# A change to a kernel

A Trainium2 kernel in raw Bass. Each change is traced through the code before it is run; then its result is given, and at the end why.

## The inputs

From the reference program:

~~~python
D_MODEL = 1024
BATCH = 1
SEQ = 512
DEPTH = 1
DEC_BATCH = 8
DEC_SEQ = 1
PAST_LEN = 4096
PAGE_SIZE = 128
MIX_WIDTH = D_MODEL
POOL_WIDTH = MIX_WIDTH // 2
POOL_GROUPS = 4
POOL_GROUP_DIM = POOL_WIDTH // POOL_GROUPS
POOL_WINDOWS = (2, 4, 8, 16)
POOL_BUF = max(POOL_WINDOWS) - 1
MLSTM_WIDTH = MIX_WIDTH - POOL_WIDTH
MLSTM_HEADS = 4
MLSTM_HEAD_DIM = MLSTM_WIDTH // MLSTM_HEADS
MLSTM_CHUNK = 64
N_MEM = 256
CA_HEADS = 4
CA_HEAD_DIM = D_MODEL // CA_HEADS
N_GROUPS = 4
EXPERTS_PER_GROUP = 4
N_EXPERTS = N_GROUPS * EXPERTS_PER_GROUP
TOP_K = 2
D_EXPERT = D_MODEL // 4
ALPHA = (2 * DEPTH) ** 0.25
BETA = (8 * DEPTH) ** -0.25
LN_EPS = 1e-5
GATE_OFF = POOL_WIDTH + 4 * MLSTM_WIDTH
IN_COLS = GATE_OFF + 2 * MLSTM_HEADS
kernel_name = "hymba_pool_mlstm_memxattn_hmoe_step"
F32 = jnp.float32
~~~

The reference program's inputs, by name, type and shape:

~~~text
x_prompt: float32 [1, 512, 1024]
x_sample: float32 [8, 1, 1024]
mem_prompt: float32 [1, 256, 1024]
cache_pool: float32 [1, 8, 15, 512]
state_mlstm_C: float32 [1, 8, 4, 128, 128]
state_mlstm_n: float32 [1, 8, 4, 128]
state_mlstm_m: float32 [1, 8, 4]
cache_mem_k: float32 [1, 8, 256, 4, 256]
cache_mem_v: float32 [1, 8, 256, 4, 256]
emb_ln_g: float32 [1024]
emb_ln_b: float32 [1024]
w_in: float32 [1, 1024, 2568]
b_i: float32 [1, 4]
b_f: float32 [1, 4]
pool_w: float32 [1, 4, 128, 128]
pool_scale: float32 [1, 512]
mlstm_norm_g: float32 [1, 512]
w_out: float32 [1, 1024, 1024]
ln1_g: float32 [1, 1024]
ln1_b: float32 [1, 1024]
ca_wq: float32 [1, 1024, 1024]
ca_wk: float32 [1, 1024, 1024]
ca_wv: float32 [1, 1024, 1024]
ca_wo: float32 [1, 1024, 1024]
ln2_g: float32 [1, 1024]
ln2_b: float32 [1, 1024]
w_gr: float32 [1, 1024, 4]
b_gr: float32 [1, 4]
w_er: float32 [1, 1024, 16]
b_er: float32 [1, 16]
w_gate: float32 [1, 16, 1024, 256]
w_up: float32 [1, 16, 1024, 256]
w_down: float32 [1, 16, 256, 1024]
ln3_g: float32 [1, 1024]
ln3_b: float32 [1, 1024]
~~~

## The kernel

This version passes the check below. Parts that the changes do not touch are left out, as marked.

~~~python
import numpy as np
import concourse.bass as bass
from concourse import mybir
from contextlib import ExitStack
F32 = mybir.dt.float32
BF16 = mybir.dt.bfloat16
U32 = mybir.dt.uint32
I32 = mybir.dt.int32
ALU = mybir.AluOpType
ACT = mybir.ActivationFunctionType
AX = mybir.AxisListType.X
D = 1024
NP_, NS = 512, 8
NTOK = NP_ + NS
TR = 128
NT = 5
SAMPLES = 3
START = [0, 128, 256, 512, 384]
# ... lines 19 to 21 left out
KC = D // 128
H, HD = 4, 128
# ... lines 24 to 27 left out
NE, NG, EG = 16, 4, 4
DE = 256
C = 128
# ... lines 31 to 34 left out
FIRST = [0, 4, 8]
# ... lines 36 to 49 left out
NPASS = len(PASS)
NFULL = len(FIRST)
NSORT = NE - NFULL
RELEASE = [max(p for p in range(NPASS) if any(part[0] == n for part in PASS[p])) for n in range(NE)]
KCOL = NPASS - NFULL
LW = 3
ALPHA = 2.0 ** 0.25
# ... lines 57 to 63 stand in the diff
BIG = -3.0e38
NOROW = 4095
def rows_of(t):
    return NS if t == SAMPLES else TR
def constants():
# ... lines 69 to 76 left out
    for g in range(4):
        for j in range(4):
            c[32 * g + j, 340 + j] = 1.0
# ... lines 80 to 86 stand in the diff
            c[lane:lane + count, i] = LOADS[n]
            c[lane:lane + count, i + KCOL + NSORT] = (rank + np.arange(count)) * NE
    i = SORT0 + KCOL
# ... lines 90 to 96 left out
def layer_kernel(nc, a, o):
    (o_xp, o_xs, o_ppool, o_pC, o_pn, o_pm, o_pmk, o_pmv, o_spool, o_sC, o_sn, o_sm) = o
    ctx = ExitStack()
    with ctx:
        def sb(name, shape, dt=F32):
            return ctx.enter_context(nc.sbuf_tensor(name, shape, dt))
        def sem(name):
            return ctx.enter_context(nc.semaphore(name))
# ... lines 105 to 109 left out
        x2_d = dram("x2_d", [NTOK, D])
        mask_d = dram("mask_d", [H, NP_])
# ... lines 112 to 115 left out
        xn = sb("xn", [128, NT, D])
        xT = sb("xT", [128, KC, NTOK])
        wring = sb("wring", [128, WR, KC, 512])
        con = sb("con", [128, COLS])
        gb = sb("gb", [128, 2, D])
# ... lines 121 to 125 left out
        smp = sb("smp", [128, 2560])
        colv = sb("colv", [128, 16])
        gcol = sb("gcol", [128, 32])
        wcol = sb("wcol", [128, NQT, H])
        st = sb("st", [128, 12])
# ... lines 131 to 136 stand in the diff
        hagg = sb("hagg", [128, NT, 2])
        den = sb("den", [128, 2, NQT])
        P = sb("P", [128, 21038])
# ... lines 140 to 142 left out
        ps = [ctx.enter_context(nc.psum_tensor(f"ps{i}", [128, 512], F32)) for i in range(8)]
        RING_A, RING_D, MBANK = ps[0:3], ps[3:6], ps[6:8]
        ident = con[:, 0:128]
        invc = con[:, 256:320].rearrange("p (g c) -> p g c", g=4)
        def view(lo, n, pat=None, **kw):
            v = P[:, lo:lo + n]
            return v.rearrange(pat, **kw) if pat else v
# ... lines 150 to 167 left out
        memn = view(16878, 2048, "p (m d) -> p m d", m=2)
# ... lines 169 to 171 left out
        irow, frow, brow, mrow, trow, zrow = [P[0:4, 16878 + 520 * i:16878 + 520 * (i + 1)] for i in range(6)]
# ... lines 173 to 179 left out
        Er = view(14830, 1024, "p (s m) -> p s m", s=4)
        qb = xT.rearrange("p k c -> p (k c)")[:, 0:4 * D].rearrange("p (s d) -> p s d", d=D)
        paz = view(14830, 2048, "p (m r c) -> p m r c", m=2, r=32)
# ... lines 183 to 189 stand in the diff
        hT = view(12960, 512, "p (s f c) -> p s f c", s=2, f=2)
        sgm = view(13472, 256)
        ysb = view(13728, 3072, "p (s d) -> p s d", s=3)
# ... lines 193 to 215 left out
        Mb16 = sb("Mb16", [TR, NT, NE], BF16)
        dst = sb("dst", [TR, 2, NT], U32)
        tokg = smp[0:TR, 1024:1024 + 2 * LW * NT].rearrange("p (t k w) -> p t k w", t=NT, k=2)
# ... lines 219 to 224 stand in the diff
        sortc = smp[:, 2304:2304 + SORTC]
        lists2 = smp[:, 2400:2400 + LW * KCOL].rearrange("p (n w) -> p n w", w=LW)
        idx2 = smp[:, 2446:2446 + KCOL].bitcast(U32)
        chosen = smp[0:1, 2462:2462 + NSORT].bitcast(I32)
        eps = sb("eps", [128, 1])
        act_full, act_free, dve_full, dve_free = sem("act_full"), sem("act_free"), sem("dve_full"), sem("dve_free")
# ... lines 231 to 249 stand in the diff
        bounce, cq_done, cupd_done = sem("bounce"), sem("cq_done"), sem("cupd_done")
        c_in = [sem(f"c_in{i}") for i in range(2)]
# ... lines 252 to 256 left out
        k_used, v_used = sem("k_used"), sem("v_used")
        nmax_done, inv_done, prob_ready = sem("nmax_done"), sem("inv_done"), sem("prob_ready")
# ... lines 259 to 265 stand in the diff
        xgT_full, xgT_act, xgT_dve = sem("xgT_full"), sem("xgT_act"), sem("xgT_dve")
        gu_full, sgm_ready, hh_ready, y_full = sem("gu_full"), sem("sgm_ready"), sem("hh_ready"), sem("y_full")
        hT_full, hT_ready = sem("hT_full"), sem("hT_ready")
# ... lines 269 to 281 stand in the diff
        block = ctx.enter_context(nc.Block())
        at, used = {}, {}
# ... lines 284 to 300 left out
        entry = lambda p: lists[:, FIRST[p]] if p < NFULL else lists2[:, p - NFULL]
        def entry_landed(p):
            return (idx_in, 16) if p < NFULL else (lists_in[p % 3], 16 * (p // 3))
        kv_src = [a["cache_mem_k"][0, b] for b in range(NS)] + [a["cache_mem_v"][0, b] for b in range(NS)]
        def add_windows(add, g, link):
            src = uT[:, g]
            for j in range(g + 1):
# ... lines 308 to 311 left out
                src = d
            return ins
        @block.tensor
        def _(pe):
            na, nd = [0], [0]
            def bank_a():
                k = na[0]
                na[0] += 1
                if k >= 3:
                    pe.wait_ge(act_free, k - 2)
                return RING_A[k % 3]
            def bank_d():
                k = nd[0]
                nd[0] += 1
                if k >= 3:
                    pe.wait_ge(dve_free, k - 2)
                return RING_D[k % 3]
            mm = nc.tensor.matmul
# ... lines 330 to 337 left out
            def project(name, cts, src=xT, groups=GRP):
                w = use_block(name)
                for ct in cts:
                    for c0, cn in groups:
                        bk = bank_a()
                        last = contract(bk[:, 0:cn], lambda k: w[:, k, ct * 128:ct * 128 + 128],
# ... lines 344 to 361 stand in the diff
                        else:
                            use_block(name)
                    last = mm(bk[:, :], memT[:, k, m * 128:m * 128 + 128], w[:, k, :], start=(k == 0), stop=(k == KC - 1))
                last.then_inc(act_full, 1)
                used[BI[name]] = (act_full, na[0])
                at["memory", name, m] = na[0]
            def transpose_cache():
                pe.wait_ge(cache_in, 16)
# ... lines 370 to 381 left out
            def transpose_x(t, ready, nth=None):
                pe.wait_ge(ready, t + 1 if nth is None else nth + 1)
                n = rows_of(t)
                for q in range(2):
                    bk = bank_a()
                    for k in range(4):
# ... lines 388 to 397 stand in the diff
            transpose_keys(0)
            memory_block("wv0", 1)
# ... lines 400 to 404 left out
            memory_block("wv1", 1)
            transpose_cache()
# ... lines 407 to 412 stand in the diff
                    for g in range(4):
                        k = 2 * g + j
                        last = mm(bk[32 * g:32 * g + 32, 0:cn], wg[:, 8 * k:8 * k + 32], xT[:, k, c0:c0 + cn], start=(j == 0), stop=(j == 1))
# ... lines 416 to 528 left out
            for i, g in enumerate((2, 3, 1, 0)):
                pe.wait_ge(dif_done, i + 1)
                for c0, cn in GRP:
# ... lines 532 to 543 stand in the diff
                    used[BI[name]] = (dve_full, nd[0])
            def rows_samples(names, src):
# ... lines 546 to 556 left out
            banks = []
# ... lines 558 to 685 left out
            def router_rows(t, bk=None):
                n = rows_of(t)
                pe.wait_ge(act_free, at["router", t])
# ... lines 689 to 697 stand in the diff
                        ni = rows_of(i)
# ... lines 699 to 715 stand in the diff
            pe.wait_ge(act_free, contexts_early)
            WC = ("wc0", "wc1")
# ... lines 718 to 723 left out
            pe.wait_ge(act_free, at["x2 rows", 0])
# ... lines 725 to 744 left out
            transpose_x(2, x2_ready)
            pe.wait_ge(act_free, at["x2 rows", 2])
# ... lines 747 to 775 stand in the diff
                pe.wait_ge(xg_in[p % 3], 16 * -(-p // 3))
                for q in range(2):
# ... lines 778 to 780 left out
                    last.then_inc(xgT_full, 1)
# ... lines 782 to 856 left out
        def _(sp):
# ... lines 858 to 868 left out
            def gate_up_load(e, n):
                s = n % WS
                sp.dma_start(gu[s][:, 0], one_expert(gate_w, e)).then_inc(gu_in[s], 16)
# ... lines 872 to 881 stand in the diff
                sp.dma_start(xn[:, t, :], xp[START[t]:START[t] + TR, :]).then_inc(x_in, 16)
            sp.dma_start(xn[0:NS, SAMPLES, :], a["x_sample"][:, 0, :]).then_inc(x_in, 16)
            sp.dma_start(gb[:, 0, :], a["emb_ln_g"].partition_broadcast(128)).then_inc(emb_in, 16)
            sp.dma_start(gb[:, 1, :], a["emb_ln_b"].partition_broadcast(128)).then_inc(emb_in, 16)
            block_load(2)
            sp.dma_start(cache, a["cache_pool"][0].rearrange("b r c -> (b r) c")).then_inc(cache_in, 16)
# ... lines 888 to 977 left out
        def _(act):
            nf = [0]
            steps = [0]
            A = nc.scalar.activation
            def full():
                k = nf[0]
                nf[0] += 1
                act.wait_ge(act_full, k + 1)
                return RING_A[k % 3]
            def link(ins):
# ... lines 988 to 997 stand in the diff
                A(dstn[:, m, hf * 512:hf * 512 + 512], bk[:, :], ACT.Copy).then_inc(act_free, 1)
                act.wait_ge(act_free, nf[0])
                out = (o_pmk if name == "k" else o_pmv)[0, 0].rearrange("(m p) h e -> p m (h e)", p=128)
                act.dma_start(out[:, m, hf * 512:hf * 512 + 512], dstn[:, m, hf * 512:hf * 512 + 512]).then_inc(mk_out if name == "k" else mv_out, 16)
            def take_keys(m):
                for q in range(2):
                    bk = full()
                    A(mkT[:, 4 * q:4 * q + 4, m * 128:m * 128 + 128], bk[:, :].rearrange("p (k c) -> p k c", k=4), ACT.Copy).then_inc(act_free, 1)
# ... lines 1006 to 1049 left out
            def weights(h):
# ... lines 1051 to 1053 left out
                for t in range(NQT):
                    bias = gcol[:, 4 * t + h:4 * t + h + 1]
# ... lines 1056 to 1148 left out
            def route_exp(n):
                r = rt[0:rows_of(n), n, :]
                act.wait_ge(rt_dve, 2 * n + 1)
                A(r[:, 20:24], r[:, 20:24], ACT.Exp, accum_out=r[:, 92:93]).then_inc(rt_act, 1)
                act.wait_ge(rt_dve, 2 * n + 2)
                A(r[:, 93:94], r[:, 93:94], ACT.Exp).then_inc(rt_act, 1)
            def take_sample_context():
                bk = full()
                assert nf[0] == at["sample context"]
                for ec in range(2):
                    src = bk[:, ec * 256:ec * 256 + 132].rearrange("p (h r) -> p h r", h=4)[:, :, 0:32:4]
                    last = A(ctxT.rearrange("p (h e) c -> p h e c", e=2)[:, :, ec, NP_:NTOK], src, ACT.Copy)
# ... lines 1161 to 1167 stand in the diff
            act.wait_ge(kq_done, NS)
            take_x(0)
# ... lines 1170 to 1177 left out
            A(ctxs, MBANK[0][:, 0:CE], ACT.Copy).then_inc(ctx_copied, 1)
            route_exp(1)
            take_sample_context()
            take_sample_rows(cross_rows)
# ... lines 1182 to 1190 stand in the diff
            take_router(4)
            turn_x(4)
# ... lines 1193 to 1195 left out
            def expert_in(p):
                act.wait_ge(xgT_full, 2 * p + 1)
                A(xgT[:, p % 3, 0:4, :], ps[0][:, :].rearrange("p (k c) -> p k c", k=4), ACT.Copy).then_inc(xgT_act, 1)
# ... lines 1199 to 1206 left out
            def expert_out(p):
# ... lines 1208 to 1211 left out
                A(ysb[:, p % 3, 0:512], ps[4][:, :], ACT.Copy, scale=entry(p)[:, 1:2]).then_inc(y_act, 1)
            act.wait_ge(x2_out, 16 * NT)
            for q in range(2):
                act.wait_ge(xgT_full, q + 1)
                last = A(xgT[:, 0, 4 * q:4 * q + 4, :], ps[6 + q][:, :].rearrange("p (k c) -> p k c", k=4), ACT.Copy)
            last.then_inc(xgT_act, 1)
            for p in range(NPASS):
                expert_exp(p)
                if p == 0:
# ... lines 1221 to 1227 stand in the diff
                        expert_in(p + 1)
                    expert_out(p - 1)
# ... lines 1230 to 1259 left out
        def _(dve):
            V = nc.vector
            nf = [0]
            steps = [0]
            def full():
                k = nf[0]
                nf[0] += 1
                dve.wait_ge(dve_full, k + 1)
                return RING_D[k % 3]
            def link(ins):
                steps[0] += 1
                ins.then_inc(dve_step, 1)
                dve.wait_ge(dve_step, steps[0])
            pows = [0]
            def statistics(t, q):
                return V.bn_stats(st_of(t)[:, 6 * q:6 * q + 6], xn[0:rows_of(t), t, q * 512:q * 512 + 512])
            def norm(t, signal, finish=True, first_known=False, meanwhile=None):
                n = rows_of(t)
                x = xn[0:n, t, :]
                if not first_known:
                    statistics(t, 0)
                link(statistics(t, 1))
                pows[0] += 1
                V.bn_aggr(agg[0:n, :], st_of(t)[:, :]).then_inc(var_ready, 1)
                dve.wait_ge(var_ready, pows[0])
                centred = V.scalar_tensor_tensor(x, x, agg[0:n, 0:1], gb[0:n, 0, :], ALU.subtract, ALU.mult)
                if not finish:
                    centred.then_inc(signal, 1)
                    dve.wait_ge(rstd_ready, pows[0])
                    return
                link(centred)
                if meanwhile:
                    meanwhile()
                dve.wait_ge(rstd_ready, pows[0])
                V.scalar_tensor_tensor(x, x, rstd[0:n, t:t + 1], gb[0:n, 1, :], ALU.mult, ALU.add).then_inc(signal, 1)
# ... lines 1295 to 1463 left out
            def take_logits(t):
                bk = full()
                n = rows_of(t)
                V.tensor_copy(rt[0:n, t, 0:20], bk[0:n, 0:20]).then_inc(dve_free, 1)
            def residual(t, signal, between=(), meanwhile=None):
                for q in range(2):
                    if q == 1:
                        for step in between:
                            step()
                    bk = full()
                    x = xn[:, t, q * 512:q * 512 + 512]
                    V.scalar_tensor_tensor(x, x, ALPHA, bk[:, :], ALU.mult, ALU.add).then_inc(dve_free, 1)
                    dve.wait_ge(dve_free, nf[0])
# ... lines 1477 to 1487 stand in the diff
            residual(1, x1_ready)
            bk = full()
# ... lines 1490 to 1492 left out
            dve.wait_ge(dve_free, nf[0])
# ... lines 1494 to 1507 left out
            bk = full()
            for h in range(H):
# ... lines 1510 to 1516 stand in the diff
                s = n % 4
# ... lines 1518 to 1562 left out
            def routing(n):
                rows = rows_of(n)
                r = rt[0:rows, n, :]
                one = {name: r[:, 88 + i:89 + i] for i, name in enumerate(("gmax", "m1", "m2", "acc", "pg", "xx", "first"))}
                return rows, r, one
            def choose(n):
                rows, r, one = routing(n)
                gmax, m1, m2, acc, first = one["gmax"], one["m1"], one["m2"], one["acc"], one["first"]
                g, e16, gx, og, o1, o2, ein = [r[:, lo:hi] for lo, hi in ((0, 4), (4, 20), (20, 24), (24, 28), (28, 32), (32, 36), (36, 40))]
                O1, O2, tmp = [r[:, lo:lo + 16].rearrange("p (g j) -> p g j", g=NG) for lo in (40, 56, 72)]
# ... lines 1573 to 1593 left out
                V.tensor_tensor(Mb16[0:rows, n, :], r[:, 40:56], r[:, 56:72], ALU.add).then_inc(mask_ready, 1)
            def gates(n):
                rows, r, one = routing(n)
                pg, xx = one["pg"], one["xx"]
                g1, g2 = [tokg[0:rows, n, k, 1:2] for k in range(2)]
                dve.wait_ge(rt_act, 2 * n + 2)
                link(V.scalar_tensor_tensor(pg, xx, 1.0, pg, ALU.add, ALU.mult))
# ... lines 1601 to 1607 stand in the diff
                last = V.scalar_tensor_tensor(tmp, bk[0:rows, n * NE:(n + 1) * NE], float(NE), con[0:rows, 320:336], ALU.mult, ALU.add)
# ... lines 1609 to 1618 stand in the diff
                V.tensor_copy(dst[0:rows, :, n], r[:, 89:91]).then_inc(dst_ready, 1)
            dve.wait_ge(gb_in, 64)
            def choose_now(n):
                dve.wait_ge(dve_free, nf[0])
# ... lines 1623 to 1643 stand in the diff
                ncol = KCOL + NSORT
                hit = sort[:, 304:304 + NE * ncol].rearrange("p (c e) -> p c e", e=NE)
                names = sort[:, 752:752 + NE * ncol].rearrange("p (c e) -> p c e", e=NE)
                kcol, row0 = sortc[:, 0:ncol], sortc[:, ncol:ncol + KCOL]
                room, mask = sortc[:, ncol + KCOL:ncol + KCOL + NSORT], sortc[:, ncol + KCOL + NSORT:SORTC]
# ... lines 1649 to 1651 left out
                picked, many = sort[:, 1200:1200 + ncol], sort[:, 1232:1232 + NE]
# ... lines 1653 to 1656 left out
                link(V.tensor_tensor(hit, by_column(rank, ncol), kcol.unsqueeze(2).broadcast_to([128, ncol, NE]), ALU.is_equal))
# ... lines 1658 to 1664 stand in the diff
                V.tensor_tensor(many[:, 0:NSORT], many[:, 0:NSORT], room, ALU.is_gt)
                link(V.tensor_scalar(many[:, NSORT:NE], total[:, 0:12:4], float(C), None, ALU.is_gt))
# ... lines 1667 to 1670 left out
            def expert_in(p):
                dve.wait_ge(xgT_full, 2 * p + 2)
# ... lines 1673 to 1698 left out
            with dve.If(over > 0):
                for i in range(3):
                    dve.wait_ge(y_out[i], 16 * (NPASS // 3))
                with dve.Fori(0, NE * NCH) as n:
# ... lines 1703 to 1714 left out
                    V.tensor_copy(hT[:, 0], ps[6][:, 0:2 * C].rearrange("p (f c) -> p f c", f=2)).then_inc(ov_dve, 1)
                    dve.wait_ge(ov_pe, n * 4 + DONE)
                    V.tensor_scalar(ysb[:, 0, 0:512], ps[4][:, :], list1[:, 1:2], None, ALU.mult).then_inc(ovs, 1)
# ... lines 1718 to 1724 stand in the diff
                centred = y_rows[0:n, t, 0, :]
                if t == SAMPLES:
# ... lines 1727 to 1749 left out
        def _(pool):
            G = nc.gpsimd
            steps = [0]
            def link(ins):
                steps[0] += 1
                ins.then_inc(pool_step, 1)
                pool.wait_ge(pool_step, steps[0])
# ... lines 1757 to 1763 left out
            pool.dma_start(colv[0:4, 8:9], col(a["b_i"][0])).then_inc(small_in, 16)
            pool.dma_start(colv[32:36, 9:10], col(a["b_f"][0])).then_inc(small_in, 16)
            pool.dma_start(colv[0:4, 10:11], col(a["b_gr"][0])).then_inc(small_in, 16)
            pool.dma_start(colv[4:20, 10:11], col(a["b_er"][0])).then_inc(small_in, 16)
            for g in range(4):
                pool.dma_start(colv[:, g:g + 1], col(a["pool_scale"][0, g * 128:g * 128 + 128])).then_inc(small_in, 16)
                pool.dma_start(colv[:, 4 + g:5 + g], col(a["mlstm_norm_g"][0, g * 128:g * 128 + 128])).then_inc(small_in, 16)
# ... lines 1771 to 1776 stand in the diff
                pows[0] += 1
                pool.wait_ge(var_ready, pows[0])
                link(G.tensor_scalar(x, agg[0:n, 1:2], LN_EPS, None, ALU.add))
                G.tensor_tensor(x, x, half[0:n, 0:1], ALU.pow).then_inc(rstd_ready, 1)
# ... lines 1781 to 1783 left out
            pool.dma_start(wg[:, 0:8 * KC].rearrange("p (k c) -> p k c", k=KC), win[:, :, GO:GO + 8]).then_inc(wgr_in, 16)
# ... lines 1785 to 1820 left out
            def update_state(b):
# ... lines 1822 to 1827 left out
                G.tensor_tensor(c, c, k, ALU.add).then_inc(cupd_done, 1)
                pool.wait_ge(cupd_done, b + 1)
                pool.dma_start(o_sC[0, b].rearrange("h v k -> v h k"), c).then_inc(c_store[BUF[b]], 16)
            def window_sums():
                pool.wait_ge(act_free, at["u", 0])
                G.tensor_tensor(sums0, uT[:, 0, PADC:PADC + NP_], uT[:, 0, PADC - 1:PADC + NP_ - 1], ALU.add).then_inc(usum_done, 1)
# ... lines 1834 to 1841 stand in the diff
            pool.wait_ge(snat_ready, 1)
            pool.dma_start(qk_d[:, 0:512], qsn).then_inc(bounce, 16)
            pool.dma_start(qk_d[:, 512:1024], ksn).then_inc(bounce, 16)
# ... lines 1845 to 1853 stand in the diff
            head_rstd(0, TR, NQT)
# ... lines 1855 to 1895 left out
            for b in range(NS):
# ... lines 1897 to 1899 left out
                G.tensor_tensor(x, x, qb[:, b % 4:b % 4 + 1].broadcast_to([128, 2, D]), ALU.mult).then_inc(kq_done, 1)
            pool.wait_ge(sq2_out, 16)
            pool.wait_ge(dve_free, at["probs", 4 * NQT - 1])
            G.memset(paz, 0.0).then_inc(paz_zero, 1)
            for w, second in ((0, 0), (2, NTOK)):
                G.iota(tokg[:, 0:SAMPLES, :, w].bitcast(I32), pattern=[[TR, SAMPLES], [second, 2]], base=0, channel_multiplier=1).then_inc(tok_ready, 1)
# ... lines 1906 to 1911 stand in the diff
                for k in range(2):
                    pool.indirect_dma_start(out=lst_d, out_offset=bass.IndirectOffsetOnAxis(ap=dst[0:m, k, n:n + 1], axis=0),
# ... lines 1914 to 1924 stand in the diff
            def list_load(p):
# ... lines 1926 to 1947 stand in the diff
            for p in range(3, NPASS + 5):
# ... lines 1949 to 1956 left out
            with pool.If(over > 0):
# ... lines 1958 to 1960 left out
                def step(i, done):
# ... lines 1962 to 1965 left out
                with pool.Fori(0, NE * NCH) as n:
                    pool.wait_ge(ov_idx, n * 16 + 16)
                    step(0, ov_turn)
                    pool.indirect_dma_start(out=xg[:, 0, :], out_offset=None, in_=x2_d, bounds_check=NTOK - 1, oob_is_err=False,
                                            in_offset=bass.IndirectOffsetOnAxis(ap=list1[:, 0:1].bitcast(U32), axis=0)).then_inc(ov_x, 16)
# ... lines 1971 to 1995 left out
~~~

## The check

Each version is built for the chip and then run in the instruction-level simulator with its race detector on. The run must end, and the outputs must be finite and agree with the reference within bounds. A version can fail by a data race, a semaphore race, a deadlock, NaN or inf, wrong values, a read of memory that it has not written, or a refusal by the build. The simulator fills memory that was never written with NaN and refuses most reads of bytes that still belong to an earlier tile.

## Change 1, to the kernel above

~~~diff
--- before.py
+++ after.py
@@ -57,7 +57,7 @@
 LN_EPS = 1e-5
 GRP = [(0, 312), (312, 208)]
 HALF = [(0, 256), (256, 256)]
-COLS = 396 + 128
+COLS = 396 + 128 + 5
 SORT0 = COLS
 SORTC = 2 * KCOL + 2 * NSORT + NE
 PADC = 16
@@ -80,7 +80,9 @@
             c[32 * g + 4 + j, 372 + j] = 1.0
         for j in range(20):
             c[32 * g + j, 376 + j] = 1.0
-    c[:, 396:396 + C] = NE * np.arange(C) + FIRST[0]
+    c[:, 396:396 + C] = NE * np.arange(C)
+    for t in range(NT):
+        c[:, 524 + t] = START[t] + np.arange(128) - NOROW
     for p in range(NFULL, NPASS):
         for n, lane, count, rank in PASS[p]:
             i = SORT0 + p - NFULL
@@ -131,6 +133,7 @@
         st_samples = sb("st_samples", [NS, 12])
         st_of = lambda t: st_samples if t == SAMPLES else st
         agg = sb("agg", [128, 2])
+        agg_samples = sb("agg_samples", [NS, 3])
         rstd = sb("rstd", [128, NT])
         half = colv[:, 12:16]
         hst = sb("hst", [128, NT, 6])
@@ -183,7 +186,7 @@
         ctxT = mixT
         xturn = view(9376, NT * D, "p (t k q) -> p t k q", t=NT, k=KC)
         xg = view(6304, 3072, "p (s d) -> p s d", s=3)
-        picks = view(6304, NT * C, "p (t c) -> p t c", t=NT)
+        picks = view(6304, 2 * NT * C, "p (e t c) -> p e t c", e=2, t=NT)
         slots16 = con[:, 396:396 + C]
         xgT = view(9376, 3072, "p (s k c) -> p s k c", s=3, k=KC)
         hrow = view(12448, 512, "p (s f) -> p s f", s=2)
@@ -219,6 +222,7 @@
         lists = smp[0:C, 1056:1056 + LW * NE].rearrange("p (e w) -> p e w", w=LW)
         list1 = smp[0:C, 1106:1106 + LW]
         flag = sb("flag", [1, 1], I32)
+        idx1 = smp[:, 2455:2456].bitcast(U32)
         turn = smp[0:1, 1001:1005]
         part3 = smp[:, 0:2 * NT].rearrange("p (t q) -> p t q", t=NT)
         mean3, square3 = smp[:, 16:16 + NT], smp[:, 24:24 + NT]
@@ -231,19 +235,20 @@
         dve_step, act_step, pool_step = sem("dve_step"), sem("act_step"), sem("pool_step")
         mem_in = [sem(f"mem_in{m}") for m in range(2)]
         wk_in = [sem(f"wk_in{q}") for q in range(3)]
-        con_in, x_in, gb_in, small_in, cache_in = [sem(s) for s in ("con_in", "x_in", "gb_in", "small_in", "cache_in")]
+        ident_in, con_in, x_in, gb_in, small_in, cache_in = [sem(s) for s in ("ident_in", "con_in", "x_in", "gb_in", "small_in", "cache_in")]
         wgr_in, st_in, emb_in = sem("wgr_in"), sem("st_in"), sem("emb_in")
         blk_in = [sem(f"blk_in{i}") for i in range(WR)]
         x0_ready, x1_ready, x2_ready, rows_out = sem("x0_ready"), sem("x1_ready"), sem("x2_ready"), sem("rows_out")
         x3_centred, x3_scaled, last_ready, x_out, half_out = [sem(s) for s in ("x3_centred", "x3_scaled", "last_ready", "x_out", "half_out")]
         var_ready, rstd_ready = sem("var_ready"), sem("rstd_ready")
         out_done, beta_out = sem("out_done"), sem("beta_out")
-        mk_out, mv_out, mask_out = sem("mk_out"), sem("mv_out"), sem("mask_out")
+        mk_out, mv_out = sem("mk_out"), sem("mv_out")
         memset_done = sem("memset_done")
         rows_act, rows_dve = sem("rows_act"), sem("rows_dve")
         mb_full, wexp_done, sel_done = sem("mb_full"), sem("wexp_done"), sem("sel_done")
         c_out, un_out, sn_out = [sem(f"c_out{i}") for i in range(2)], sem("un_out"), sem("sn_out")
         sig_done = sem("sig_done")
+        x2_samples = sem("x2_samples")
         hn_ready, snat_ready = sem("hn_ready"), sem("snat_ready")
         sgate_dif, sgate_exp = sem("sgate_dif"), sem("sgate_exp")
         usum_done, dif_done = sem("usum_done"), sem("dif_done")
@@ -259,7 +264,7 @@
         s_nmax, s_exp, s_prob, paz_zero = sem("s_nmax"), sem("s_exp"), sem("s_prob"), sem("paz_zero")
         x2_out, x2_turned, ctx_copied = sem("x2_out"), sem("x2_turned"), sem("ctx_copied")
         rt_act, rt_dve = sem("rt_act"), sem("rt_dve")
-        mask_ready, dst_ready, lst_zero, lst_out, idx_in = [sem(s) for s in ("mask_ready", "dst_ready", "lst_zero", "lst_out", "idx_in")]
+        mask_ready, dst_ready, lst_zero, lst_out, idx_in, picks_ready = [sem(s) for s in ("mask_ready", "dst_ready", "lst_zero", "lst_out", "idx_in", "picks_ready")]
         xg_in = [sem(f"xg_in{i}") for i in range(3)]
         gu_in = [sem(f"gu_in{i}") for i in range(WS)]
         dn_in = [sem(f"dn_in{i}") for i in range(WS)]
@@ -269,13 +274,13 @@
         y_act, y_dve = sem("y_act"), sem("y_dve")
         y_out = [sem(f"y_out{i}") for i in range(3)]
         sum_full, row_parts = sem("sum_full"), sem("row_parts")
-        sortc_in, chosen_ready, idx2_ready, pick_known = [sem(s) for s in ("sortc_in", "chosen_ready", "idx2_ready", "pick_known")]
+        sortc_in, chosen_ready, idx_ready = [sem(s) for s in ("sortc_in", "chosen_ready", "idx_ready")]
         lists_in = [sem(f"lists_in{i}") for i in range(3)]
         flag_ready, ov_go, ov_turn, ov_back = sem("flag_ready"), sem("ov_go"), sem("ov_turn"), sem("ov_back")
         hsteps, ovs = sem("hsteps"), sem("ovs")
         x3_mean, x3_square, x3_root, x3_rstd = sem("x3_mean"), sem("x3_square"), sem("x3_root"), sem("x3_rstd")
         x3_in = [sem(f"x3_in{t}") for t in range(NT)]
-        xa_ready, tok_ready = sem("xa_ready"), sem("tok_ready")
+        rows_scaled, tok_ready = sem("rows_scaled"), sem("tok_ready")
         ov_w, ov_idx, ov_x, ov_pe, ov_sg, ov_dve, ov_out = [sem(s) for s in ("ov_w", "ov_idx", "ov_x", "ov_pe", "ov_sg", "ov_dve", "ov_out")]
         TURNED, MULTIPLIED, HIDDEN_TURNED, DONE = 1, 2, 3, 4
         COPIED, HIDDEN, HIDDEN_COPIED, SCALED = 1, 2, 3, 4
@@ -344,18 +349,19 @@
                                         lambda k: src[:, k, c0:c0 + cn])
                         last.then_inc(act_full, 1)
                 used[BI[name]] = (act_full, na[0])
-            pe.wait_ge(con_in, 16)
-            for m in range(2):
+            pe.wait_ge(ident_in, 16)
+            def turn_memory(m, banks):
                 pe.wait_ge(mem_in[m], 16)
                 for q in range(2):
-                    bk = bank_a() if q == 0 else bank_d()
                     for k in range(4):
-                        last = nc.tensor.transpose(bk[:, k * 128:k * 128 + 128], memn[:, m, (4 * q + k) * 128:(4 * q + k + 1) * 128], ident)
+                        last = nc.tensor.transpose(banks[q][:, k * 128:k * 128 + 128], memn[:, m, (4 * q + k) * 128:(4 * q + k + 1) * 128], ident)
                     last.then_inc(act_full if q == 0 else dve_full, 1)
-            def memory_block(name, m):
+            def memory_block(name, m, between=None):
                 w = wring[:, 0] if name == "wk0" else use_block(name)
                 bk = bank_a()
                 for k in range(KC):
+                    if k == 5 and between:
+                        between()
                     if name == "wk0" and m == 0 and k % 2 == 0:
                         if k < 6:
                             pe.wait_ge(wk_in[k // 2], 16)
@@ -388,10 +394,14 @@
                         last = nc.tensor.transpose(bk[:, k * n:k * n + n], xn[0:n, t, (4 * q + k) * 128:(4 * q + k + 1) * 128], ident[0:n, 0:n])
                     last.then_inc(act_full, 1)
                 at["x2 rows", t] = na[0]
-            for m in range(2):
-                pe.wait_ge(act_free, m + 1)
-                pe.wait_ge(dve_free, m + 1)
-                memory_block("wk0", m)
+            turn_memory(0, (bank_a(), bank_d()))
+            second = (bank_a(), bank_d())
+            pe.wait_ge(act_free, 1)
+            pe.wait_ge(dve_free, 1)
+            memory_block("wk0", 0, lambda: turn_memory(1, second))
+            pe.wait_ge(act_free, 2)
+            pe.wait_ge(dve_free, 2)
+            memory_block("wk0", 1)
             for m in range(2):
                 memory_block("wk1", m)
             memory_block("wv0", 0)
@@ -407,6 +417,7 @@
             transpose_x(4, x0_ready)
             pe.wait_ge(act_free, na[0])
             pe.wait_ge(wgr_in, 48)
+            pe.wait_ge(con_in, 16)
             for c0, cn in GRP:
                 bk = bank_a()
                 for j in range(2):
@@ -532,12 +543,12 @@
                     bk = bank_a()
                     mm(bk[:, 0:cn], poolw[:, g, :], uT[:, g, PADC + c0:PADC + c0 + cn], start=True, stop=True).then_inc(act_full, 1)
             at["pool"] = na[0]
-            def rows_project(t, names, src, between=None):
+            def rows_project(t, names, src, between=None, step=KC // 2):
                 for name in names:
                     w = use_block(name)
                     bk = bank_d()
                     for k in range(KC):
-                        if k == KC // 2 and between:
+                        if k == step and between:
                             between()
                         last = mm(bk[:, :], src[:, k, START[t]:START[t] + TR], w[:, k, :], start=(k == 0), stop=(k == KC - 1))
                     last.then_inc(dve_full, 1)
@@ -689,9 +700,9 @@
                 bk = bk or bank_d()
                 mm(bk[0:n, 0:20], lgT[:, t % 2, 0:n], con[:, 376:396], start=True, stop=True).then_inc(dve_full, 1)
                 at.setdefault(("router rows", t), nd[0])
-            def count_choices(n):
+            def count_choices(n, bk=None):
                 pe.wait_ge(mask_ready, n + 1)
-                bk = bank_d()
+                bk = bk or bank_d()
                 for t in range(n, n + (2 if n == NT - 1 else 1)):
                     m = rows_of(min(t, NT - 1))
                     for i in range(min(t + 1, NT)):
@@ -699,17 +710,28 @@
                         last = mm(bk[0:m, t * NE:t * NE + NE], (trib if i == t else onesb)[0:ni, 0:m], Mb16[0:ni, i, :],
                                   start=(i == 0), stop=(i == min(t, NT - 1)))
                 last.then_inc(dve_full, 1)
+            ORDER = (0, 1, 2, SAMPLES, 4)
             def pick_rows(t):
                 n = rows_of(t)
-                pe.wait_ge(dst_ready, t + 1)
+                pe.wait_ge(picks_ready, 2 * ORDER.index(t) + 1)
                 pe.wait_ge(x2_turned, t + 1)
                 for q in range(2):
                     if t == 0:
                         mm(ps[6 + q][:, :], ident, con[:, 128:129].broadcast_to([128, 512]), start=True, stop=False)
                     for j in range(4):
-                        last = mm(ps[6 + q][:, j * C:j * C + C], xturn[0:n, t, 4 * q + j, :], picks[0:n, t, :], start=False, stop=(t == NT - 1 and j == 3))
-                    if t == NT - 1:
+                        last = mm(ps[6 + q][:, j * C:j * C + C], xturn[0:n, t, 4 * q + j, :], picks[0:n, 0, t, :], start=False, stop=(t == 4 and j == 3))
+                    if t == 4:
                         last.then_inc(xgT_full, 1)
+            def pick_tokens():
+                pe.wait_ge(picks_ready, 2 * NT)
+                bk = bank_d()
+                for t in range(NT):
+                    n = rows_of(t)
+                    last = mm(bk[:, 0:1], picks[0:n, 1, t, :], con[0:n, 524 + t:525 + t], start=(t == 0), stop=(t == NT - 1))
+                last.then_inc(dve_full, 1)
+            def spare():
+                pe.wait_ge(act_free, na[0] - 2)
+                return RING_A[na[0] % 3]
             def keep_running(bank, n):
                 for _ in range(n):
                     mm(bank[:, 0:336], ident, con[:, 0:336], start=True, stop=True)
@@ -747,29 +769,33 @@
             router(2)
             count_choices(1)
             router_rows(2)
-            rows_project(4, WC[1:2], ctxT, lambda: transpose_x(SAMPLES, x2_ready))
+            counts_bank = bank_d()
+            rows_project(4, WC[1:2], ctxT, lambda: count_choices(2, counts_bank), 6)
             for name in WC:
                 used[BI[name]] = (dve_full, nd[0])
+            transpose_x(SAMPLES, x2_samples, 0)
+            pick_rows(0)
             pe.wait_ge(act_free, na[0])
             router(SAMPLES)
+            pick_rows(1)
             router_rows(SAMPLES)
-            count_choices(2)
-            pick_rows(0)
-            pick_rows(1)
-            transpose_x(4, x2_ready)
+            transpose_x(4, x2_ready, 3)
+            keep_running(spare(), 1)
             pe.wait_ge(act_free, na[0])
             router(4)
             router_rows(4)
             pick_rows(2)
             count_choices(3)
-            keep_running(RING_A[na[0] % 3], 5)
+            keep_running(spare(), 4)
             count_choices(4)
-            pick_rows(3)
+            pick_rows(SAMPLES)
             pick_rows(4)
-            pe.wait_ge(dve_free, nd[0])
+            pick_tokens()
             pe.wait_ge(act_free, na[0])
             GU, YB, HT = ps[2:4], ps[4:6], ps[6:8]
             def turn_rows(p):
+                if p == 1:
+                    pe.wait_ge(dve_free, nd[0])
                 if p > 1:
                     pe.wait_ge(xgT_act, p)
                     pe.wait_ge(xgT_dve, p - 1)
@@ -872,10 +898,12 @@
                 sp.dma_start(gu[s][:, 1], one_expert(up_w, e)).then_inc(gu_in[s], 16)
             def down_load(e, n):
                 sp.dma_start(dn[n % WS], one_expert(down_w, e)).then_inc(dn_in[n % WS], 16)
-            for m in range(2):
+            def memory_load(m):
                 sp.dma_start(memn[:, m, :], a["mem_prompt"][0, m * 128:m * 128 + 128, :]).then_inc(mem_in[m], 16)
+            memory_load(0)
             for q in range(4):
                 sp.dma_start(wring[:, 0, 2 * q:2 * q + 2, :], BLOCKS[0][1][:, 2 * q:2 * q + 2, :]).then_inc(wk_in[q] if q < 3 else blk_in[0], 16)
+            memory_load(1)
             block_load(1)
             xp = a["x_prompt"][0]
             for t in PROMPT:
@@ -988,10 +1016,11 @@
                 steps[0] += 1
                 ins.then_inc(act_step, 1)
                 act.wait_ge(act_step, steps[0])
-            act.dma_start(con[:, :], a["consts"][:, 0:COLS]).then_inc(con_in, 16)
+            act.dma_start(ident, a["consts"][:, 0:128]).then_inc(ident_in, 16)
             for m in range(2):
                 bk = full()
                 A(memT[:, 0:4, m * 128:m * 128 + 128], bk[:, :].rearrange("p (k c) -> p k c", k=4), ACT.Copy).then_inc(act_free, 1)
+            act.dma_start(con[:, 128:COLS], a["consts"][:, 128:COLS]).then_inc(con_in, 16)
             def take_memory(name, hf, m):
                 dstn = mkn if name == "k" else mv
                 bk = full()
@@ -1161,7 +1190,10 @@
                 last.then_inc(act_free, 1)
             def turn_x(t):
                 n = rows_of(t)
-                act.wait_ge(x2_ready, t + 1)
+                if t == SAMPLES:
+                    act.wait_ge(x2_samples, 1)
+                else:
+                    act.wait_ge(x2_ready, min(t, 3) + 1)
                 A(xturn[0:n, t], xn[0:n, t, :].rearrange("p (q k) -> p k q", k=KC), ACT.Copy).then_inc(x2_turned, 1)
                 act.wait_ge(x2_turned, t + 1)
                 act.dma_start(x2_d[START[t]:START[t] + n, :], xturn[0:n, t].rearrange("p k q -> p (k q)")).then_inc(x2_out, 16)
@@ -1182,9 +1214,12 @@
             at["cross rows"] = nf[0]
             take_x(2)
             take_router(2)
+            act.wait_ge(rstd_ready, 2 * NT + 4)
+            x = xn[0:NS, SAMPLES, :]
+            A(x, x, ACT.Identity, scale=rstd[0:NS, SAMPLES:SAMPLES + 1], bias=agg_samples[:, 2:3]).then_inc(rows_scaled, 1)
             turn_x(2)
+            route_exp(2)
             take_x(SAMPLES)
-            route_exp(2)
             take_router(SAMPLES)
             turn_x(SAMPLES)
             take_x(4)
@@ -1221,7 +1256,7 @@
                     expert_in(1)
                     for t in range(NT):
                         n = rows_of(t)
-                        A(xn[0:n, t, :], xn[0:n, t, :], ACT.Copy, scale=ALPHA).then_inc(xa_ready, 1)
+                        A(xn[0:n, t, :], xn[0:n, t, :], ACT.Copy, scale=ALPHA).then_inc(rows_scaled, 1)
                 else:
                     expert_hidden(p - 1)
                     if p + 1 < NPASS:
@@ -1477,11 +1512,15 @@
                     if q == 0:
                         statistics(t, 0)
                 norm(t, signal, first_known=True, meanwhile=meanwhile)
-            def residual_samples(rows, signal):
+            def residual_samples(rows):
                 dve.wait_ge(act_free, at[rows])
                 x = xn[0:NS, SAMPLES, :]
                 link(V.scalar_tensor_tensor(x, x, ALPHA, mixed_rows if rows == "mixed rows" else cross_rows, ALU.mult, ALU.add))
-                norm(SAMPLES, signal)
+            def sample_statistics():
+                statistics(SAMPLES, 0)
+                link(statistics(SAMPLES, 1))
+                pows[0] += 1
+                V.bn_aggr(agg_samples[:, 0:2], st_samples[:, :]).then_inc(var_ready, 1)
             dve.wait_ge(gb_in, 32)
             residual(0, x1_ready)
             carried(7)
@@ -1510,7 +1549,8 @@
                 last = V.scalar_tensor_tensor(mixT[:, 4 + h, NP_:NTOK], bk[:, h * NS:h * NS + NS], colv[:, 4 + h:5 + h], sgT[:, h, NP_:NTOK], ALU.mult, ALU.mult)
             last.then_inc(dve_free, 1)
             residual(4, x1_ready)
-            residual_samples("mixed rows", x1_ready)
+            residual_samples("mixed rows")
+            norm(SAMPLES, x1_ready)
             NQ = NQT * 4
             def finish_probs(n):
                 dve.wait_ge(act_free, at["attend", n])
@@ -1601,7 +1641,7 @@
                 link(V.reciprocal(g1, pg))
                 link(V.tensor_tensor(g2, g1, xx, ALU.mult))
             total = sort[:, 0:NE]
-            def list_rows(n):
+            def pick_slots(n):
                 rows, r, one = routing(n)
                 bk = full()
                 tmp = r[:, 72:88]
@@ -1609,10 +1649,15 @@
                 if n == NT - 1:
                     last = V.tensor_copy(total, bk[:, NT * NE:(NT + 1) * NE])
                 last.then_inc(dve_free, 1)
-                V.tensor_tensor(r[:, 95:96], r[:, 40:41], r[:, 56:57], ALU.add).then_inc(pick_known, 1)
+                mask, slot = r[:, 96:98], r[:, 98:100]
+                V.tensor_tensor(mask, r[:, 40:48:4], r[:, 56:64:4], ALU.add)
                 dve.wait_ge(dve_free, nf[0])
-                dve.wait_ge(pick_known, n + 1)
-                V.tensor_scalar(picks[0:rows, n, :], slots16[0:rows, :], tmp[:, 0:1], r[:, 95:96], ALU.is_equal, ALU.mult)
+                link(V.tensor_tensor(slot, tmp[:, 0:8:4], con[0:rows, 320:328:4], ALU.subtract))
+                for e in range(2):
+                    V.tensor_scalar(picks[0:rows, e, n, :], slots16[0:rows, :], slot[:, e:e + 1], mask[:, e:e + 1], ALU.is_equal, ALU.mult).then_inc(picks_ready, 1)
+            def name_slots(n):
+                rows, r, one = routing(n)
+                tmp = r[:, 72:88]
                 both = r[:, 40:72].rearrange("p (k e) -> p k e", k=2)
                 link(V.tensor_tensor(both, both, tmp.unsqueeze(1).broadcast_to([rows, 2, NE]), ALU.mult))
                 link(V.tensor_reduce(r[:, 89:91], both, AX, ALU.add))
@@ -1623,21 +1668,27 @@
                 choose(n)
             def list_now(n):
                 gates(n)
-                list_rows(n)
+                pick_slots(n)
+                name_slots(n)
             residual(0, x2_ready)
             sample_softmax()
             residual(1, x2_ready, between=(take_sample_probs,))
             residual(2, x2_ready, between=(lambda: take_logits(0), lambda: choose_now(0), lambda: take_logits(1), lambda: choose_now(1)))
             list_now(0)
-            residual(4, x2_ready, between=(lambda: residual_samples("cross rows", x2_ready), lambda: list_now(1),
-                                           lambda: take_logits(2), lambda: choose_now(2)), meanwhile=lambda: gates(2))
+            residual_samples("cross rows")
+            sample_statistics()
+            residual(4, x2_ready, between=(lambda: list_now(1), lambda: take_logits(2), lambda: choose_now(2), lambda: list_now(2)))
             take_logits(SAMPLES)
-            list_rows(2)
             choose_now(SAMPLES)
             take_logits(4)
             choose_now(4)
-            list_now(SAMPLES)
-            list_now(4)
+            pick_slots(SAMPLES)
+            pick_slots(4)
+            bk = full()
+            V.tensor_scalar(idx1, bk[:, 0:1], float(NOROW), None, ALU.add).then_inc(idx_ready, 1)
+            for n in (SAMPLES, 4):
+                gates(n)
+                name_slots(n)
             def sort_experts():
                 dve.wait_ge(sortc_in, 16)
                 key, above, rank = sort[:, 16:32], sort[:, 32:288].rearrange("p (e f) -> p e f", f=NE), sort[:, 288:304]
@@ -1658,7 +1709,7 @@
                 link(V.tensor_tensor(names[:, :, :], hit, by_column(expert, ncol), ALU.mult))
                 link(V.tensor_reduce(picked, names, AX, ALU.add))
                 V.tensor_copy(chosen, picked[0:1, KCOL:ncol]).then_inc(chosen_ready, 1)
-                V.tensor_tensor(idx2, picked[:, 0:KCOL], row0, ALU.add).then_inc(idx2_ready, 1)
+                V.tensor_tensor(idx2, picked[:, 0:KCOL], row0, ALU.add).then_inc(idx_ready, 1)
                 counted = names[:, 0:NSORT]
                 link(V.tensor_tensor(counted, hit[:, KCOL:ncol], by_column(total, NSORT), ALU.mult))
                 link(V.tensor_reduce(many[:, 0:NSORT], counted, AX, ALU.add))
@@ -1718,7 +1769,7 @@
                     V.tensor_scalar(ysb[:, 0, 512:D], ps[5][:, :], list1[:, 1:2], None, ALU.mult).then_inc(ov_dve, 1)
                     dve.wait_ge(ov_out, n * 16 + 16)
             dve.wait_ge(gb_in, 96)
-            dve.wait_ge(xa_ready, NT)
+            dve.wait_ge(rows_scaled, 1 + NT)
             for i, t in enumerate(LAST_NORM):
                 n = rows_of(t)
                 x, r = xn[0:n, t, :], rstd[0:n, t:t + 1]
@@ -1771,6 +1822,20 @@
             pool.dma_start(n0, a["state_mlstm_n"][0].rearrange("b h k -> b (h k)")).then_inc(st_in, 16)
             pool.dma_start(sg8[:, 28:32], a["state_mlstm_m"][0]).then_inc(st_in, 16)
             pows = [0]
+            def samples_rstd():
+                x = rstd[0:NS, SAMPLES:SAMPLES + 1]
+                mean = agg_samples[:, 0:1]
+                pows[0] += 1
+                pool.wait_ge(var_ready, pows[0])
+                link(G.tensor_scalar(x, agg_samples[:, 1:2], LN_EPS, None, ALU.add))
+                link(G.tensor_tensor(x, x, half[0:NS, 0:1], ALU.pow))
+                link(G.tensor_tensor(mean, mean, x, ALU.mult))
+                G.tensor_scalar(agg_samples[:, 2:3], mean, -1.0, None, ALU.mult).then_inc(rstd_ready, 1)
+            def samples_affine():
+                x = xn[0:NS, SAMPLES, :]
+                pool.wait_ge(rows_scaled, 1)
+                link(G.tensor_tensor(x, x, gb[0:NS, 0, :], ALU.mult))
+                G.tensor_tensor(x, x, gb[0:NS, 1, :], ALU.add).then_inc(x2_samples, 1)
             def norm_rstd(t):
                 n = rows_of(t)
                 x = rstd[0:n, t:t + 1]
@@ -1834,8 +1899,8 @@
             pool.wait_ge(rows_dve, 1)
             pool.dma_start(o_pm[0, 0].rearrange("(c one) -> c one", one=1), colv[0:4, 11:12]).then_inc(out_done, 16)
             pool.wait_ge(rows_dve, 2)
-            pool.dma_start(mask_d, mrow[:, 0:NP_]).then_inc(mask_out, 16)
-            pool.wait_ge(mask_out, 16)
+            pool.dma_start(mask_d, mrow[:, 0:NP_]).then_inc(bounce, 16)
+            pool.wait_ge(bounce, 16)
             for h in range(H):
                 pool.dma_start(masks_of[h], mask_d[h].partition_broadcast(128)).then_inc(mb_full, 16)
             masks(0)
@@ -1845,9 +1910,9 @@
             pool.dma_start(swc_d, sg8[:, 16:20]).then_inc(bounce, 16)
             pool.dma_start(o_sn[0].rearrange("b h k -> b (h k)"), n0).then_inc(sn_out, 16)
             pool.dma_start(o_sm[0], sg8[:, 8:12]).then_inc(out_done, 16)
-            pool.wait_ge(bounce, 48)
+            pool.wait_ge(bounce, 64)
             pool.dma_start(wcb[:, :, :].rearrange("p b h -> p (b h)"), swc_d.rearrange("b h -> (b h)").partition_broadcast(128)).then_inc(bounce, 16)
-            pool.wait_ge(bounce, 64)
+            pool.wait_ge(bounce, 80)
             pool.wait_ge(lst_zero, 16)
             load_state(0)
             load_state(1)
@@ -1906,6 +1971,15 @@
                 for t in (SAMPLES, 4):
                     G.iota(tokg[:, t, :, w].bitcast(I32), pattern=[[second, 2]], base=START[t], channel_multiplier=1).then_inc(tok_ready, 1)
             pool.wait_ge(tok_ready, 6)
+            def gather(p):
+                s = p % 3
+                if p >= 3:
+                    pool.wait_ge(xgT_full, 2 * (p - 2))
+                if p > 1:
+                    pool.wait_ge(*entry_landed(p))
+                index = idx1 if p == 1 else entry(p)[:, 0:1].bitcast(U32)
+                pool.indirect_dma_start(out=xg[:, s, :], out_offset=None, in_=x2_d, bounds_check=NTOK - 1, oob_is_err=False,
+                                        in_offset=bass.IndirectOffsetOnAxis(ap=index, axis=0)).then_inc(xg_in[s], 16)
             def scatter_lists(n):
                 pool.wait_ge(dst_ready, n + 1)
                 m = rows_of(n)
@@ -1914,11 +1988,16 @@
                                             in_=tokg[0:m, n, k, :].bitcast(U32), in_offset=None).then_inc(lst_out, 16)
             for t in range(3):
                 norm_rstd(t)
+            samples_rstd()
             scatter_lists(0)
-            norm_rstd(SAMPLES)
+            samples_affine()
             scatter_lists(1)
             norm_rstd(4)
-            for n in range(2, NT):
+            scatter_lists(2)
+            pool.wait_ge(x2_out, 16 * NT)
+            pool.wait_ge(idx_ready, 1)
+            gather(1)
+            for n in range(3, NT):
                 scatter_lists(n)
             pool.wait_ge(lst_out, 16 * 2 * NT)
             pool.dma_start(lists.bitcast(U32), lst_e[0:C, :, :]).then_inc(idx_in, 16)
@@ -1926,22 +2005,13 @@
                 i = p - NFULL
                 pool.indirect_dma_start(out=lists2[:, i, :].bitcast(U32), out_offset=None, in_=lst_d,
                                         in_offset=bass.IndirectOffsetOnAxis(ap=idx2[:, i:i + 1], axis=0)).then_inc(lists_in[p % 3], 16)
-            def gather(p):
-                s = p % 3
-                if p >= 3:
-                    pool.wait_ge(xgT_full, 2 * (p - 2))
-                pool.wait_ge(*entry_landed(p))
-                pool.indirect_dma_start(out=xg[:, s, :], out_offset=None, in_=x2_d, bounds_check=NTOK - 1, oob_is_err=False,
-                                        in_offset=bass.IndirectOffsetOnAxis(ap=entry(p)[:, 0:1].bitcast(U32), axis=0)).then_inc(xg_in[s], 16)
             def scatter(p):
                 pool.wait_ge(y_act, p + 1)
                 pool.wait_ge(y_dve, p + 1)
                 pool.indirect_dma_start(out=y_d, out_offset=bass.IndirectOffsetOnAxis(ap=entry(p)[:, 2:3].bitcast(U32), axis=0),
                                         in_=ysb[:, p % 3, :], in_offset=None, bounds_check=2 * NTOK - 1, oob_is_err=False).then_inc(y_out[p % 3], 16)
-            pool.wait_ge(x2_out, 16 * NT)
-            for p in (1, 2):
-                gather(p)
-            pool.wait_ge(idx2_ready, 1)
+            gather(2)
+            pool.wait_ge(idx_ready, 2)
             for p in range(3, 6):
                 list_load(p)
             norm_vectors("ln3_g", "ln3_b")
~~~

### Trace

1. Inventory in diff order.
   - `COLS` goes 524 to 529; constants get token columns 524..528, and `slots16` loses `FIRST[0]`.
   - `agg_samples` [8,3] is new.
   - `picks` grows to 1280 columns; `idx1` is `smp` column 2455.
   - Semaphores: `ident_in`, `x2_samples`, `picks_ready`, `rows_scaled`, `idx_ready` in; `mask_out`, `pick_known`, `idx2_ready`, `xa_ready` out.
   - PE: memory transposes interleaved, `con_in` waited later, `count_choices(2)` inside a projection, `pick_rows` reordered, `pick_tokens` and `spare` new, the `dve_free` wait moved into `turn_rows(1)`.
   - SP and ACT: load order changed, `con` split, sample scale on ACT.
   - DVE: `residual_samples` split, `list_rows` split into `pick_slots` and `name_slots`.
   - Pool: `samples_rstd`, `samples_affine`, early `gather(1)`, `bounce` thresholds raised by 16.

2. Start-up. Do the interleaved memory transposes disorder the ring? `turn_memory(0)` takes A0 and D0, `second` takes A1 and D1, the projection takes A2. At k=5 `turn_memory(1, second)` signals A1, so `act_full` is 2 before A2 makes it 3. ACT takes two `full()` banks and then the projection. The open group is in another bank, so its bits survive. The next block waits for both free counts at 2. This is ordered.

3. Split constants. `ident` lands under `ident_in`, waited before the first transpose. The rest is under `con_in`, waited before the gate matmul. `keep_running`, which reads `con[:, 0:336]`, is defined below that point. Readers on hidden lines cannot be tested.

4. `bounce`. The mask store makes 16 and is waited alone. Two `qk_d` stores and `swc_d` make 64; `pool.wait_ge(bounce, 64)` needs all of them. The broadcast makes 80, waited at 80. The printed counts agree.

5. Sample norm. Pool increments of `rstd_ready` are 5 + 5, then tiles 0, 1, 2, then `samples_rstd`: 14. ACT waits `2 * NT + 4` = 14. DVE issues its `var_ready` in the order 0, 1, 2, samples, 4, and Pool consumes the same order. The arithmetic is x*rstd + (-mean*rstd), then times `gb` 0 plus `gb` 1, which is the layer norm. DVE waited `gb_in` 64 before producing `var_ready` 14, so Pool's `gb` reads are ordered. `Identity` takes both [P,1] operands on ACT. Tile 4 still uses `agg`, with no sample write in between.

6. Counts of `x2_ready`. Now only tiles 0, 1, 2 and 4 raise it, to 4. PE uses `transpose_x(4, x2_ready, 3)`, waiting 4; ACT uses `min(t, 3) + 1` = 4 and `x2_samples` for samples. `rows_scaled` is 1 from the sample scale and 6 at the end, matching `1 + NT`.

7. Can the middle section lock? PE D order is count 1, router rows 2, `counts_bank`, the WC1 bank. DVE takes count 1, logits 2, count 2, then the second residual half: the same order. With `counts_bank` as index k, WC1 needs k-1 frees, ending with count 1, which DVE frees in `list_now(1)` first. `count_choices(2)` at k=6 needs `mask_ready` 3, from `choose_now(2)`, which needs only router rows 2. `gates(2)` needs `route_exp(2)`; ACT reaches it after `rstd_ready` 14 and `x2_ready` 3, both earlier. Pool reaches `norm_rstd(4)` after `dst_ready` 2 and `rows_scaled` 1, both available. No cycle appears.

8. The tail. PE emits router rows S, router rows 4, count 3, count 4, tokens; DVE takes logits S, logits 4, slots S, slots 4, then the token bank. These match. `picks_ready` waits are 1, 3, 5, 7, 9 for tiles 0, 1, 2, S, 4, meaning e=0 of each is written; tokens wait for 10.

9. Does early `pick_rows(0)` collide with old users of `ps[6]`? It follows `transpose_x(SAMPLES, x2_samples, 0)`. That needs the ACT scale, issued after the `MBANK[0]` copy, and DVE work after the sample softmax. The bank is quiet.

10. Slot arithmetic. `r[:, 40:48:4]` gives experts 0 and 4, the first two of `FIRST`. `slot` subtracts `con[320]` and `con[324]`, leaving 16*rank if those columns hold the expert numbers; the line is left out. `mask` is unlinked, but the following `slot` is linked and an op stands between it and the scalar use; the Trainium skill's VectorE page says an intervening op removes the stale scalar read. Columns 96..99 need `rt` 100 wide; its declaration is left out.

11. Token index. One-hot times (START+p-4095), plus 4095, gives the token, or 4095 for an empty lane, which `bounds_check` skips. `idx1` at 2455 follows `idx2` exactly when `KCOL` is 9; the value is not printed. A larger `KCOL` would put it inside `idx2`. The spacing 2446 + 9 is consistent with 9, while the 448-column `hit` area would permit up to 15. This remains open.

12. `picks` spans 6304..7583 and xg slot 1 starts at 7328, so `picks[1, 3:5]` overlaps the early gather. `gather(1)` waits `idx_ready` 1, raised after DVE reads the bank of `pick_tokens`, which is after the last picks read. Slot 0 is gathered later still. The overlap is closed. The gather source is closed by `x2_out` 16 * NT.

13. `spare()` waits `na-2` frees and returns the bank of use `na-3`: freed. After the last `pick_rows`, `act_free` is waited in full, but `dve_free` only in `turn_rows(1)`. Can pass 0 write a bank DVE still reads? `pick_rows(4)` waits `picks_ready` 9, which follows the free of count 4, so only the token bank is outstanding. `GU` includes ps[3], one ring D bank. If gate/up of pass 0 comes before `turn_rows(1)` and writes ps[3], and the token bank is ps[3], DVE's read is unordered. Both the order and nd mod 3 sit in left-out lines, so this is a possibility, not a finding.

14. Space. Growth is 20 bytes plus a 12-byte tile; net one semaphore. Small.

15. Weighing. Every printed count and ring order agrees. The riskiest new access is `gather(1)` over the tail of `picks`, closed by `pool.wait_ge(idx_ready, 1)`. Residual doubt: the token bank against ps[3], column 2455, and the width of `rt`. The forecast is a pass, with a race as the chief alternative.

Verdict before the run: it passes the check (chance of passing: 68 in 100).

### Result

The version deadlocked.

~~~text
DeadlockException: Deadlock detected!
simulate(): machine quiescent with 21 timeline(s) still parked — deadlock:
  core 0 I-1824: parked on SemWait { wait: SyncWait { sync_type: semaphore, id: 103, ant_name: Some("dve_free"), wait_mode: sem_ge_imm, wait_value: Some(89), wait_reg: None }, receive_overhead_ns: 12 }
  core 0 I-2833: parked on SemWait { wait: SyncWait { sync_type: semaphore, id: 212, ant_name: Some("gu_full"), wait_mode: sem_ge_imm, wait_value: Some(2), wait_reg: None }, receive_overhead_ns: 0 }
  core 0 I-3793: parked on SemWait { wait: SyncWait { sync_type: semaphore, id: 209, ant_name: Some("xgT_full"), wait_mode: sem_ge_imm, wait_value: Some(3), wait_reg: None }, receive_overhead_ns: 8 }
  core 0 I-5020: parked on SemWait { wait: SyncWait { sync_type: semaphore, id: 209, ant_name: Some("xgT_full"), wait_mode: sem_ge_imm, wait_value: Some(4), wait_reg: None }, receive_overhead_ns: 7 }
[cut]
~~~

## Trying a fix

The message parks one wait on `dve_free` at 89, likely `pe.wait_ge(dve_free, nd[0])` in `turn_rows(1)`, and two on `xgT_full` at 3 and 4, the counts of ACT's and DVE's `expert_in(1)`, which that turn must raise. The owner of the `gu_full` wait is not printed; the list is cut. `pick_tokens` takes a bank through `bank_d()`, so `nd[0]` grows by one, but the new DVE read into `idx1` raises only `idx_ready`. `dve_free` therefore ends at 88, against step 8's match. The repair chosen returns that bank. Raising `dve_free` there keeps ring and count equal for every later wait; lowering PE's threshold would leave them apart. Pool can wait for that same count, recorded in `at`, leaving `idx_ready` to `idx2` alone.

~~~diff
--- before.py
+++ after.py
@@ -726,4 +726,5 @@
                 pe.wait_ge(picks_ready, 2 * NT)
                 bk = bank_d()
+                at["tokens"] = nd[0]
                 for t in range(NT):
                     n = rows_of(t)
@@ -1686,5 +1687,5 @@
             pick_slots(4)
             bk = full()
-            V.tensor_scalar(idx1, bk[:, 0:1], float(NOROW), None, ALU.add).then_inc(idx_ready, 1)
+            V.tensor_scalar(idx1, bk[:, 0:1], float(NOROW), None, ALU.add).then_inc(dve_free, 1)
             for n in (SAMPLES, 4):
                 gates(n)
@@ -1996,5 +1997,5 @@
             scatter_lists(2)
             pool.wait_ge(x2_out, 16 * NT)
-            pool.wait_ge(idx_ready, 1)
+            pool.wait_ge(dve_free, at["tokens"])
             gather(1)
             for n in range(3, NT):
@@ -2012,5 +2013,5 @@
                                         in_=ysb[:, p % 3, :], in_offset=None, bounds_check=2 * NTOK - 1, oob_is_err=False).then_inc(y_out[p % 3], 16)
             gather(2)
-            pool.wait_ge(idx_ready, 2)
+            pool.wait_ge(idx_ready, 1)
             for p in range(3, 6):
                 list_load(p)
~~~

The token read now brings `dve_free` to 89, so PE can turn pass 1, and Pool's `gather(1)` still follows the write of `idx1` and the last read of `picks`. `idx_ready` then counts only `idx2`, so its threshold is 1. Use 89 falls on `ps[4]`, outside `GU`, which eases step 13. Races later in the run remain untested; a pass is likely. Chance of passing: 82 in 100.

The patched version passed the check.

The pass confirms that the missing count of `dve_free` was the fault, and the check found no second one behind it; the patched version was not run on a chip. The patch cures the fault and gives up no overlap: Pool still waits for the same DVE instruction before `gather(1)`. The edits were tested only together. `turn_rows` could instead wait for one count less plus `idx_ready`, which leaves count and ring apart.

## Why change 1 failed

The rule comes from the code: a wait for `dve_free` at `nd[0]` needs one increment of it for each `bank_d()` counted by then. A chip would hang too, since nothing printed supplies the missing increment, and the Trainium skill's page on debugging hangs names unsatisfiable semaphore waits as a cause. The passing kernel had the same full wait before the passes, and there `list_rows` and `take_logits` free the banks they take.

The trace in hindsight. Step 8 stopped short at "then the token bank. These match." The two orders do match, but it paired takes with takes and never asked which semaphore the token read raises. Step 13 then quoted the very wait, "`dve_free` only in `turn_rows(1)`", and called the token bank "outstanding", assuming that its free would come. Step 12 even used that instruction's `idx_ready`. Counting increments for the last `full()`, next to `last.then_inc(dve_free, 1)` in `pick_slots`, would have shown one too few. Step 15's "Every printed count and ring order agrees" is false for the same reason.

Step 13's suspicion, a race on ps[3], falls with the message: at 89 banks the token bank has index 88, and 88 mod 3 is 1, so it is ps[4], outside `GU`. It is inside `YB`; the patched version keeps that bank and the late wait, and its run reported no race.

To carry over. When a change adds a take of a ring bank, match each take that a wait counts on the producer with one increment of that ring's free semaphore on the consumer, especially where the consumer's instruction signals some other semaphore instead, and then recount every wait on the free semaphore.
